# A change to a kernel

A Trainium2 kernel in Tile. Each change is traced through the code before it is run; then its result is given, and at the end why.

## The inputs

From the reference program:

~~~python
D_MODEL = 1024
BATCH = 1
SEQ = 1024
DEPTH = 2
CHUNK = 64
Q_BLOCK = 128
FOX_HEADS = 8
FOX_HEAD_DIM = 64
FOX_WIDTH = FOX_HEADS * FOX_HEAD_DIM
POOL_WINDOWS = (2, 4, 8, 16)
POOL_GROUPS = len(POOL_WINDOWS)
POOL_WIDTH = D_MODEL - FOX_WIDTH
POOL_GROUP_DIM = POOL_WIDTH // POOL_GROUPS
EVEN_IN_WIDTH = 3 * FOX_WIDTH + FOX_HEADS + POOL_WIDTH
LRU_WIDTH = D_MODEL
LRU_HEADS = 4
LRU_HEAD_DIM = LRU_WIDTH // LRU_HEADS
CONV_WIDTH = 4
LRU_C = 8.0
D_FF = -(-8 * D_MODEL // (3 * 256)) * 256
RMS_EPS = 1e-6
DEPTH_2 = 1
MLSTM_HEADS = 4
MLSTM_WIDTH = D_MODEL
MLSTM_HEAD_DIM = MLSTM_WIDTH // MLSTM_HEADS
MLSTM_CHUNK = 128
S5_WIDTH = D_MODEL // 2
S5_GROUP = 16
S5_GROUPS = S5_WIDTH // S5_GROUP
S5_STATE = 64
DT_MIN = 0.001
DT_MAX = 0.1
N_BRANCHES = 2
NORM_EPS = 1e-6
IN_TOTAL = 3 * MLSTM_WIDTH + 2 * MLSTM_HEADS + 2 * S5_WIDTH + N_BRANCHES * D_MODEL
_first_inputs = second_inputs
_narrow_inputs = second_inputs
_drawn_inputs = setup_inputs
def setup_inputs(seed=0):
    out = dict(first_inputs(seed))
    for name, value in second_inputs(seed + 1).items():
        if name != "x":
            out[name + "_2"] = value
    return out
def setup_inputs(seed=0):
    import zlib
    import numpy as np
    out = dict(_drawn_inputs(seed))
    spreads = {}
    factors = {'od_b_a': 22.238, 'od_b_x': 8.0, 'b_i_2': 3.681, 'b_glu_2': 2.885}
    for name, (base, spread) in spreads.items():
        noise = np.random.default_rng([zlib.crc32(name.encode()), seed]).standard_normal(out[name].shape)
        drawn = base * np.exp(spread * noise) if base else spread * noise
        out[name] = __import__('jax').numpy.asarray(drawn.astype(out[name].dtype))
    for name, factor in factors.items():
        out[name] = (out[name] * factor).astype(out[name].dtype)
    return out
~~~

## The kernel

This version passes the check below. Parts that the changes do not touch are left out, as marked.

~~~python
from contextlib import ExitStack
from itertools import chain
import numpy as np
import concourse.bass as bass
import concourse.tile as tile
from concourse import mybir
from concourse._compat import with_exitstack
from concourse.masks import make_identity
F32 = mybir.dt.float32
F32R = mybir.dt.float32r
I32 = mybir.dt.int32
BF16 = mybir.dt.bfloat16
AF = mybir.ActivationFunctionType
ALU = mybir.AluOpType
AX = mybir.AxisListType
PSUM = bass.MemoryType.PSUM
D = 1024
NT = 8
T = 512
NH = 2
FFT = 22
EPS = 1e-6
NEG = -1e30
GATE, UP, DOWN = 0, 22, 0
PI = 3.141592653589793
MAGIC = 12582912.0
def f(ap):
    return ap.bitcast(F32)
class Pair:
    def __init__(self, hi, lo):
        self.t = hi, lo
    def __getitem__(self, key):
        assert key[0] == slice(None)
        t = self.t[key[1]]
        return t[(slice(None),) + key[2:]] if len(key) > 2 else t
class Weights:
    def __init__(self, parts, q=4, k0=0):
        self.parts, self.q, self.k0 = parts, q, k0
    def h(self, k):
        k += self.k0
        return self.parts[k // self.q][:, 0, k % self.q]
    def l(self, k):
        k += self.k0
        return self.parts[k // self.q][:, 1, k % self.q]
    def part(self, k0):
        return Weights(self.parts, self.q, self.k0 + k0)
class Model:
    def __init__(self, ctx, tc, io, slots=27, nt2=18):
        self.tc, self.nc, self.io = tc, tc.nc, io
        nc = self.nc
        P = lambda name, bufs=1, **k: ctx.enter_context(tc.tile_pool(name=name, bufs=bufs, **k))
# ... lines 52 to 57 left out
        self.ident = c.tile([128, 128], F32, name="ident")
        make_identity(nc, self.ident)
        self.ones2 = c.tile([128, 2], F32, name="ones2")
        nc.vector.memset(self.ones2, 1.0)
        self.pv = c.tile([128, io["pv"].shape[1]], F32, name="pvt")
# ... lines 63 to 67 left out
    held, turns = (), 0
    def store(self, dst, t):
        self.held = list(self.held) + [(self.turns + 12, dst, t)]
    def flush(self, upto=1 << 30):
        while self.held and self.held[0][0] <= upto:
            _, dst, t = self.held.pop(0)
            self.nc.sync.dma_start(dst, t)
    def tick(self, n=1):
        self.turns += 1
        self.flush(self.turns)
        for e in list(self.bg):
            e[2] += n * e[1]
            while e[2] >= 1:
                e[2] -= 1
                if next(e[0], self) is self:
                    self.bg.remove(e)
                    break
    spread = 1
    def etick(self, n=1):
        if not self.spread:
            self.tick(n)
    def drain(self, g=None):
        if g is None:
            while self.bg:
                self.tick()
            return
        for _ in g:
            pass
        self.bg = [e for e in self.bg if e[0] is not g]
    def start(self, g, rate=1):
        self.bg = list(self.bg) + [[g, rate, 0]]
        return g
    def setup(self):
        pass
    def col(self, name, k, n=1):
        o = self.io["pvmap"][name] + k
        return self.pv[:, o:o + n]
    def _t(self, shape, dt, tag, bufs, name):
        return self.p.tile(list(shape), dt, tag=tag, bufs=bufs, name=name)
    def t4(self, name, shape=(128, 2, T), dt=F32R):
        return self._t(shape, dt, "t4", self.nslots, name)
    def t2(self, name, shape=(128, T), dt=F32):
        return self._t(shape, dt, "t2", self.nt2, name)
    def pair(self, name):
        return Pair(self.t2(name, dt=F32R), self.t2(name, dt=F32R))
    def small(self, name, shape, dt=F32, bufs=2):
        return self._t(shape, dt, name, bufs, name)
    def ps(self, name, shape=(128, T), dt=F32):
        return self.pp.tile(list(shape), dt, tag="ps", bufs=3, name=name)
    def pa(self, name, shape=(128, T), dt=F32):
        return self.pp.tile(list(shape), dt, tag="pa", bufs=3, name=name)
    def pn(self, name, shape=(128, T), dt=F32):
        return self.pp.tile(list(shape), dt, tag="pn", bufs=2, name=name)
    ahead = 90
    def early(self, n):
        return self.tc.high_priority(offset=n)
    def wraw(self, src):
        nk = src.shape[1]
        with self.early(self.ahead):
            raw = self.p.tile([128, 8, 128], F32, tag="raw", bufs=3, name="raw")[:, :nk]
            self.nc.sync.dma_start(raw, src)
        return raw
    def wsplit(self, raw, first=False):
        nc = self.nc
        nk = raw.shape[1]
        with self.early(self.ahead):
            sp = self.p.tile([128, 2, 4, 128], F32R, tag="wsp", bufs=8, name="wsp")[:, :, :nk]
            if first:
                nc.gpsimd.tensor_scalar(sp[:, 0], raw, 1.0, 0.0, ALU.mult, ALU.add)
            else:
                nc.scalar.activation(sp[:, 0], raw, AF.Copy)
        with self.early(self.ahead):
            nc.vector.tensor_tensor(sp[:, 1], raw, f(sp[:, 0]), ALU.subtract)
        return sp
    def wtile(self, src, first=False):
        raw = self.wraw(src)
        return Weights([self.wsplit(raw[:, k:min(k + 4, src.shape[1])], first) for k in range(0, src.shape[1], 4)])
    def wquad(self, s0, s1, rest=False):
        G = self.nc.gpsimd
# ... lines 147 to 150 left out
        def split(n, raw):
            w[n] = Weights([self.wsplit(raw)], q)
        if not rest:
            split("a11", r0[:, lo])
        with self.early(self.ahead):
            t = self.p.tile([128, 8, 128], F32, tag="wss", bufs=1, name="wss")
            G.tensor_tensor(t[:, lo], r1[:, lo], r1[:, hi], ALU.add)
        with self.early(self.ahead):
            G.tensor_tensor(t[:, hi], t[:, lo], r0[:, lo], ALU.subtract)
        with self.early(self.ahead):
            t4 = self.p.tile([128, 4, 128], F32, tag="ws1", bufs=1, name="ws1")[:, :q]
            G.tensor_tensor(t4, r0[:, hi], t[:, hi], ALU.subtract)
        with self.early(self.ahead):
            G.tensor_tensor(r1[:, lo], r0[:, lo], r1[:, lo], ALU.subtract)
        split("s1", t[:, lo])
# ... lines 166 to 172 left out
    def wpair(self, arr, c, ks=slice(None)):
        return [self.wtile(arr[2 * c + i][:, ks]) for i in range(2)]
    def mm3(self, ps, sp, xs, wk0=0, order=None, part=(0, None), bg=0):
        nc = self.nc
        order = order or range(len(xs))
        for i, k in list(enumerate(order))[slice(*part)]:
            h, l = sp.h(wk0 + k), sp.l(wk0 + k)
            nc.tensor.matmul(ps, h, xs[k][:, 0], start=i == 0, stop=False)
            nc.tensor.matmul(ps, h, xs[k][:, 1], start=False, stop=False)
            nc.tensor.matmul(ps, l, xs[k][:, 0], start=False, stop=i == len(xs) - 1)
            if bg and self.spread:
                self.tick(bg / len(xs))
    def split(self, src, name, scale=1.0, dst=None, low=None):
        nc = self.nc
        t = dst if dst is not None else self.t4(name)
        nc.scalar.activation(t[:, 0], src, AF.Copy, scale=scale)
        if isinstance(scale, float) and scale == 1.0:
            (low or nc.vector).tensor_tensor(t[:, 1], src, f(t[:, 0]), ALU.subtract)
        else:
            nc.vector.scalar_tensor_tensor(t[:, 1], src, scale, f(t[:, 0]), ALU.mult, ALU.subtract)
        return t
    def fetch(self, srcs, ahead=3):
        srcs, q = list(srcs), []
        self.flush()
        for i in range(len(srcs)):
            while len(q) < min(i + 1 + ahead, len(srcs)):
                t = self.t2("xt")
                self.nc.sync.dma_start(t, srcs[len(q)])
                q.append(t)
            yield q[i]
    def sumsq_step(self, acc, src):
        nc = self.nc
        q = self.t2("sq")
        nc.scalar.activation(q, src, AF.Square)
        if acc is not None:
            nc.vector.tensor_tensor(q, q, acc, ALU.add)
        return q
    def colsum(self, ss):
        pst = self.pn("sst")
        ss = ss if isinstance(ss, list) else [ss]
        n = len(ss)
        for i, s in enumerate(ss):
            for b in range(4):
                self.nc.tensor.matmul(pst[:, 2 * b:2 * b + 2], s[:, 128 * b:128 * b + 128], self.ones2, start=n == 1 or i + b == 0, stop=n == 1 or i + b == n + 2)
        return pst
    def rstd(self, ss, inv_n, eps=None, pool=False):
        with self.early(-20):
            return self._rstd(ss, inv_n, eps, pool)
# ... lines 221 to 232 left out
        for _ in range(3):
# ... lines 234 to 242 left out
    def bcast(self, r):
        pb = self.pn("rb")
        for b in range(4):
            self.nc.tensor.transpose(pb[:, 128 * b:128 * b + 128], r[:, b:b + 1].to_broadcast([128, 128]), self.ident)
        return pb
    def norm_steps(self, h, gname, gi, out, keep=None):
        nc = self.nc
        pb = self.bcast(self.r[h])
        for k, t in enumerate(self.fetch(self.x[h][:NT])):
            nc.vector.scalar_tensor_tensor(t, t, self.col(gname, gi * NT + k), pb, ALU.mult, ALU.mult)
            if keep:
                self.store(keep[k], t)
            out.append(self.split(t, "xs", low=nc.vector if k % 2 else nc.gpsimd))
            yield
    def stats_steps(self, h):
        ss = None
        for k in range(NT):
            t = self.t2("xt")
            self.nc.sync.dma_start(t, self.x[h][k])
            ss = self.sumsq_step(ss, t)
            yield
        yield
        self.r[h] = self.rstd(ss, 1.0 / D)
        yield
    def first_loads(self, h, wsrc):
        w, ts = [], []
        for k in range(NT + 2):
            if k in (0, 5, 8, 9):
                w.append(self.wtile(wsrc[len(w)], True))
            if k < NT:
                ts.append(self.t2("xf"))
                self.nc.sync.dma_start(ts[k], self.x[h][k])
        return w, ts
    def first_raw(self, ts, gname, gi):
        nc = self.nc
        out, ss = [], None
# ... lines 279 to 293 left out
    def first_norm(self, ts, rb, gname, gi, out):
        nc = self.nc
        for k in range(NT):
            t = ts[k]
            nc.vector.scalar_tensor_tensor(t, t, self.col(gname, gi * NT + k), rb, ALU.mult, ALU.mult)
            out.append(self.split(t, "xs", low=nc.vector if k % 2 else nc.gpsimd))
            yield
    def finish_steps(self, h, m, ss, gname, gi, dst=None, last=False, pool=False):
# ... lines 302 to 306 left out
        yield
        rs = self.rstd(ss, 1.0 / D)
        yield
        pb = self.bcast(rs)
        s2, new, done = None, dst or self.xres[h], []
        def stored(s2):
            k, t = done.pop()
            nc.sync.dma_start(new[k], t)
            return s2 if dst is not None else self.sumsq_step(s2, t)
        for k in range(NT):
            mf = m[k // 2][:, k % 2]
            nc.vector.scalar_tensor_tensor(mf, mf, self.col(gname, gi * NT + k), pb, ALU.mult, ALU.mult)
            if k or not last:
                t = next(xin)
            (nc.gpsimd if (last or pool) and k % 2 == 0 else nc.vector).tensor_tensor(t, t, mf, ALU.add)
            if last:
                nc.sync.dma_start(new[k], t)
            else:
                if k:
                    s2 = stored(s2)
                done.append((k, t))
            yield
        if not last:
            s2 = stored(s2)
        self.x[h] = new
        if dst is None:
            yield
            self.r[h] = self.rstd(s2, 1.0 / D)
    def finish(self, *a, rate=1, **k):
        self.fin = self.start(self.finish_steps(*a, **k), rate)
    def finished(self):
        self.drain(self.fin)
    def proj_begin(self, w, xs, order, g, n=1):
        out = []
        for c in range(n):
            out.append((self.ps("po"), self.wtile(w[c])))
            for i in range(NT - 1):
                self.mm3(*out[c], xs, order=order, part=(i, i + 1))
                if i % n == 0:
                    next(g, None)
        self.drain(g)
        return out
    def proj_out(self, w, xs, order=None, begun=(), last=False):
        nc = self.nc
        m, ss = [], None
        for c in range(8):
            if c % 2 == 0:
                m.append(self.t4("m", dt=F32))
            mt = m[-1][:, c % 2]
            ps, sp = begun[c] if c < len(begun) else (self.ps("po"), self.wtile(w[c]))
            self.mm3(ps, sp, xs, order=order, part=(-1 if c < len(begun) else 0, None), bg=1)
            if last and c == 7:
                ss = [ss, self.sumsq_step(None, ps)]
            nc.scalar.activation(mt, ps, AF.Copy)
            if not (last and c == 7):
                ss = self.sumsq_step(ss, mt)
        return m, ss
    def sum_steps(self, load, q, B):
        nc = self.nc
        have = "b11" in B
        names = ("b11", "b21", "b22", "t1", "t2", "t3", "t4")
        for n in names:
            B.setdefault(n, [])
        for k in range(q):
            a, b = load(k, 0), load(k, 1)
            yield
            c, d = load(q + k, 0), load(q + k, 1)
            yield
            t = self.t2("s1")
            nc.vector.tensor_tensor(t, b, a, ALU.subtract)
            if not have:
                B["b11"].append(self.split(a, "b11"))
            B["t1"].append(self.split(t, "st1"))
            nc.vector.tensor_tensor(b, d, b, ALU.subtract)
            yield
            B["b22"].append(self.split(d, "b22", low=nc.gpsimd))
            nc.vector.tensor_tensor(d, d, t, ALU.subtract)
            B["t2"].append(self.split(d, "st2"))
            yield
            B["t3"].append(self.split(b, "st3"))
            if not have:
                B["b21"].append(self.split(c, "b21"))
            nc.vector.tensor_tensor(c, c, d, ALU.subtract)
            B["t4"].append(self.split(c, "st4", dst=self.pair("st4") if k == q - 1 else None))
            yield
    def prod(self, ps, w, xs, start, bg):
        nc = self.nc
        n = len(xs)
        for k in range(n):
            h, l = w.h(k), w.l(k)
            nc.tensor.matmul(ps, h, xs[k][:, 0], start=start and k == 0, stop=False, skip_group_check=not start)
            nc.tensor.matmul(ps, h, xs[k][:, 1], start=False, stop=False, skip_group_check=not start)
            nc.tensor.matmul(ps, l, xs[k][:, 0], start=False, stop=k == n - 1, skip_group_check=not start)
            self.tick(bg / n)
    def quad(self, w, B, sink, bank, m1=None, bg=0.3):
        nc = self.nc
        Y, Z, X = bank("qy"), bank("qz"), bank("qx")
        rest = m1 is not None
        cp = lambda o, i: nc.scalar.activation(o, i, AF.Copy)
        if not rest:
            self.prod(Y, w["a11"], B["b11"], True, bg)
            m1 = self.t2("qm1")
            cp(m1, Y)
        self.prod(Z, w["s1"], B["t1"], True, bg)
        v5 = self.t2("qv5")
        cp(v5, Z)
        self.prod(Y, w["s2"], B["t2"], rest, bg)
        u2 = self.t2("qu2")
        if rest:
            nc.vector.tensor_tensor(u2, Y, m1, ALU.add)
        else:
            cp(u2, Y)
        self.prod(Z, w["s4"], B["b22"], False, bg)
        sink(0, 1, Z, u2)
        self.prod(Y, w["s3"], B["t3"], False, bg)
        u3 = self.t2("qu3")
        if rest:
            nc.vector.tensor_tensor(u3, Y, m1, ALU.add)
        else:
            cp(u3, Y)
        nc.gpsimd.tensor_tensor(v5, v5, u3, ALU.add)
        sink(1, 1, v5, None)
        if rest:
            self.prod(X, w["a22"], B["t4"], True, bg)
            sink(1, 0, X, u3)
        else:
            self.prod(X, w["a12"], B["b21"], True, bg)
            sink(0, 0, X, m1)
            self.prod(Y, w["a22"], B["t4"], False, bg)
            sink(1, 0, Y, None)
    def norm_keep(self, h, gname, gi, B, keep):
        nc = self.nc
        pb = self.bcast(self.r[h])
        B["b11"], B["b21"] = [], []
        for k, t in enumerate(self.fetch(self.x[h][:NT])):
            nc.vector.scalar_tensor_tensor(t, t, self.col(gname, gi * NT + k), pb, ALU.mult, ALU.mult)
            self.store(keep[k], t)
            B["b11" if k < NT // 2 else "b21"].append(self.split(t, "xs", low=nc.vector if k % 2 else nc.gpsimd))
            yield
    def ffn_sums(self, gname, gi, B, keep):
        nc = self.nc
        pb = self.bcast(self.r[1])
        got = self.fetch([(keep if h == 0 else self.x[h])[k + j] for k in range(NT // 2) for j in (0, NT // 2) for h in range(2)])
        def load(k, h):
            t = next(got)
            if h:
                nc.vector.scalar_tensor_tensor(t, t, self.col(gname, gi * NT + k), pb, ALU.mult, ALU.mult)
            return t
        yield from self.sum_steps(load, NT // 2, B)
    def ffn_first(self, l, j, B, st):
        nc, io = self.nc, self.io
        xs = B["b11"] + B["b21"]
        ps, w = [], []
        for i, a in enumerate((io["wg"], io["wu"])):
            w.append(self.wtile(a[l, j]))
            ps.append(self.ps("pf"))
            self.prod(ps[i], w[i], xs[:4], True, 1)
            m1 = self.t2("m1")
            nc.scalar.activation(m1, ps[i], AF.Copy)
            self.store(self.m1d[j + i], m1)
        for i in range(2):
            self.prod(ps[i], w[i].part(4), xs[4:], False, 1)
            if i == 0:
                th = self.t2("th")
                nc.scalar.activation(th, ps[0], AF.Tanh, scale=0.5)
                nc.vector.scalar_tensor_tensor(th, th, 1.0, ps[0], ALU.add, ALU.mult)
        nc.vector.tensor_tensor(th, th, ps[1], ALU.mult)
        self.store(self.hidd[0][j], th)
    def ffn_quad(self, l, j, B, rest):
        nc, io = self.nc, self.io
        g = {}
        def whole(a, b):
            if b is None:
                return a
            t = self.t2("qt")
            nc.vector.tensor_tensor(t, a, b, ALU.add)
            return t
        def gate(i, h, a, b):
            a = whole(a, b)
            t = g[i, h] = self.t2("th")
            nc.scalar.activation(t, a, AF.Tanh, scale=0.5)
            nc.vector.scalar_tensor_tensor(t, t, 1.0, a, ALU.add, ALU.mult)
        def up(i, h, a, b):
            t = g[i, h]
            nc.vector.tensor_tensor(t, whole(a, b), t, ALU.mult)
            self.store(self.hidd[h][j + i], t)
        for i, (a, sink) in enumerate(((io["wg"], gate), (io["wu"], up))):
            m1 = None
            if rest:
                m1 = self.t2("m1")
                self.flush()
                nc.sync.dma_start(m1, self.m1d[j + i])
            self.quad(self.wquad(a[l, j], a[l, j + 1], rest), B, sink, self.pa if i else self.ps, m1)
    def hid_steps(self, h, out):
        for t in self.fetch(self.hidd[h]):
            out.append(self.split(t, "hid", 0.5))
            yield
    def ffn_down(self, l, h, hid, n0=0):
        nc = self.nc
        m, ss = [], None
        for c in range(8):
            if c % 2 == 0:
                m.append(self.t4("m", dt=F32))
            mt = m[-1][:, c % 2]
            ps = self.ps("pd")
            for k0 in range(0, FFT, 8):
                n = min(8, FFT - k0)
                sp = self.wtile(self.io["wd"][l, c][:, k0:k0 + n])
                for k in range(n):
                    h_, l_, x = sp.h(k), sp.l(k), hid[k0 + k]
                    nc.tensor.matmul(ps, h_, x[:, 0], start=k0 + k == 0, stop=False)
                    nc.tensor.matmul(ps, h_, x[:, 1], start=False, stop=False)
                    nc.tensor.matmul(ps, l_, x[:, 0], start=False, stop=k0 + k == FFT - 1)
                    self.tick(1 / 8)
            nc.scalar.activation(mt, ps, AF.Copy)
            ss = self.sumsq_step(ss, mt)
        return m, ss
    def ffn(self, l, B, keep, pre, hook, beside, F, done=0):
        self.ahead = 90
        n = FFT // 2
        for j in range(n - F + done, n):
            if j == n - F + done + 3:
                self.finished()
                nb = self.start(self.ffn_sums(*pre, B, keep), 5.2 / (F - done - 3))
            self.ffn_first(l, 2 * j, B, None)
        self.drain(nb)
        self.ahead = 150
        hid = [], []
        for j in range(n):
            if j == n - 1:
                nb = self.start(self.hid_steps(0, hid[0]), 3.0)
            self.ffn_quad(l, 2 * j, B, j >= n - F)
        self.flush()
        self.drain(nb)
        self.ahead = 90
        bg = self.start(*beside)
        m, ss = self.ffn_down(l, 0, hid[0])
        hid[0].clear()
        nb = self.start(self.hid_steps(1, hid[1]), 3.0)
        self.drain(nb)
        self.finish(0, m, ss, "ffn_post_g", l)
        nb = self.start(chain(self.after(self.fin), hook()), 1.0)
        m, ss = self.ffn_down(l, 1, hid[1])
        self.drain(nb)
        self.drain(bg)
        self.finish(1, m, ss, "ffn_post_g", l, rate=1 if l else 0.85)
    def after(self, g):
        while any(e[0] is g for e in self.bg):
            yield
    def log1p_exp(self, x, shape):
        nc = self.nc
        e = self.small("lpe", shape)
        nc.vector.scalar_tensor_tensor(e, x, -1.0, x, ALU.mult, ALU.max)
        nc.scalar.activation(e, e, AF.Exp, scale=-1.0)
        z = self.small("lpz", shape)
        nc.vector.tensor_scalar(z, e, 2.0, None, ALU.add)
        nc.vector.reciprocal(z, z)
        nc.vector.tensor_tensor(z, z, e, ALU.mult)
        u = self.small("lpu", shape)
        nc.vector.tensor_tensor(u, z, z, ALU.mult)
        p = self.small("lpp", shape)
        nc.vector.tensor_scalar(p, u, 1.0 / 19, None, ALU.mult)
        for c in (17, 15, 13, 11, 9, 7, 5, 3):
            nc.vector.scalar_tensor_tensor(p, p, 1.0 / c, u, ALU.add, ALU.mult)
        nc.vector.scalar_tensor_tensor(p, p, 1.0, z, ALU.add, ALU.mult)
        nc.vector.tensor_scalar(p, p, 2.0, None, ALU.mult)
        return p
    def setup_l1(self):
        nc, c = self.nc, self.cp
        lam = self.col("od_lam", 0, NT)
        sp = self.log1p_exp(lam, [128, NT])
        neg = self.small("sln", [128, NT])
        nc.vector.tensor_scalar(neg, lam, -1.0, 0.0, ALU.mult, ALU.max)
        self.sp4 = c.tile([128, NT], F32, name="sp4")
        self.nsp4 = c.tile([128, NT], F32, name="nsp4")
        self.hba = c.tile([128, NT], F32, name="hba")
        self.hbx = c.tile([128, NT], F32, name="hbx")
        nc.vector.tensor_tensor(neg, neg, sp, ALU.add)
        nc.vector.tensor_scalar(self.sp4, neg, 4.0, None, ALU.mult)
        nc.vector.tensor_scalar(self.nsp4, neg, -4.0, None, ALU.mult)
        nc.vector.tensor_scalar(self.hba, self.col("od_b_a", 0, NT), 0.5, None, ALU.mult)
        nc.vector.tensor_scalar(self.hbx, self.col("od_b_x", 0, NT), 0.5, None, ALU.mult)
        self.l1_halo = c.tile([128, NT, 3], F32, name="l1h")
        self.l1_carry = c.tile([128, NT], F32, name="l1c")
    def conv4(self, ps, wname, bname, k, halo, first, last, name):
        nc = self.nc
        w = lambda i: self.col(wname, i * NT + k)
        y = self.t2(name)
        nc.scalar.activation(y, ps, AF.Identity, scale=w(3), bias=self.col(bname, k))
        for i in range(3):
            s = 3 - i
            nc.vector.scalar_tensor_tensor(y[:, s:], ps[:, :T - s], w(i), y[:, s:], ALU.mult, ALU.add)
            if not first:
                nc.vector.scalar_tensor_tensor(y[:, :s], halo[:, i:], w(i), y[:, :s], ALU.mult, ALU.add)
        if not last:
            nc.vector.tensor_copy(halo, ps[:, T - 3:])
        return y
    def gelu2(self, ps, name, shape=(128, T)):
        nc = self.nc
        t = self.t2(name, shape)
        nc.scalar.activation(t, ps, AF.Square)
        nc.gpsimd.tensor_scalar(t, t, 0.044715, 1.0, ALU.mult, ALU.add)
        nc.vector.tensor_tensor(t, t, ps, ALU.mult)
        nc.scalar.activation(t, t, AF.Tanh, scale=0.7978845608028654)
        nc.vector.scalar_tensor_tensor(t, t, 1.0, ps, ALU.add, ALU.mult)
        return t
    def odd_conv(self, xs, h, hd, st):
        st["xc"], st["xcs"] = [], []
        for i, sp in enumerate(self.wpair(self.io["od_in"], 4 + hd)):
            k = 2 * hd + i
            ps = self.ps("pxr")
            self.mm3(ps, sp, xs, bg=1)
            y = self.conv4(ps, "od_conv_w", "od_conv_b", k, self.l1_halo[:, k], h == 0, h == NH - 1, "xc")
            st["xc"].append(y)
            st["xcs"].append(self.split(y, "xcs"))
            self.etick()
    def odd_gate(self, xs, hd, st):
        st["gl"] = []
        for sp in self.wpair(self.io["od_in"], hd):
            pg = self.ps("pg")
            self.mm3(pg, sp, xs, bg=1)
            st["gl"].append(self.gelu2(pg, "gl"))
            self.etick()
    def odd_rec(self, h, hd, st, out):
        nc = self.nc
        xc, xcs = st["xc"], st["xcs"]
        wax = self.wpair(self.io["od_ax"], hd)
        e = self.t4("re", dt=F32)
        a, ty = [], []
        for i in range(2):
            k = 2 * hd + i
            pr = self.pa("pr")
            self.mm3(pr, wax[i], xcs, wk0=0, bg=0.5)
            a.append(self.t2("ra"))
            nc.scalar.activation(a[i], pr, AF.Tanh, scale=0.5, bias=self.hba[:, k:k + 1])
            s4, n4 = self.sp4[:, k:k + 1], self.nsp4[:, k:k + 1]
            ty.append(self.t2("rt"))
            nc.scalar.activation(ty[i], a[i], AF.Tanh, scale=s4, bias=s4)
            nc.scalar.activation(a[i], a[i], AF.Exp, scale=n4, bias=n4)
            nc.scalar.activation(e[:, i], a[i], AF.Square)
            nc.vector.scalar_tensor_tensor(e[:, i], e[:, i], 1.0, ty[i], ALU.add, ALU.mult)
            pi = self.pa("pi")
            self.mm3(pi, wax[i], xcs, wk0=2, bg=0.5)
            nc.scalar.activation(ty[i], pi, AF.Tanh, scale=0.5, bias=self.hbx[:, k:k + 1])
            nc.vector.scalar_tensor_tensor(ty[i], ty[i], 1.0, xc[i], ALU.add, ALU.mult)
            self.etick()
        nc.scalar.activation(e, e, AF.Sqrt, scale=0.0625)
        for i in range(2):
            k = 2 * hd + i
            nc.vector.tensor_tensor(ty[i], ty[i], e[:, i], ALU.mult)
            nc.vector.tensor_tensor_scan(a[i], a[i], ty[i], 0.0 if h == 0 else self.l1_carry[:, k:k + 1], ALU.mult, ALU.add)
            if h < NH - 1:
                nc.vector.tensor_copy(self.l1_carry[:, k:k + 1], a[i][:, T - 1:])
            t = st["gl"][i]
            nc.vector.tensor_tensor(t, t, a[i], ALU.mult)
            out.append(self.split(t, "yo", low=nc.gpsimd))
    def setup_l0(self):
        nc, c = self.nc, self.cp
        self.ident_bf = c.tile([128, 128], BF16, name="ident_bf")
        nc.vector.tensor_copy(self.ident_bf, self.ident)
        self.twice = c.tile([16, 8], F32, name="twice")
        nc.vector.tensor_tensor(self.twice, self.ident[:16, 0:8], self.ident[:16, 8:16], ALU.add)
        self.mt = c.tile([128, 512], BF16, name="mask_t")
        nc.vector.memset(self.mt, 0.0)
        ms = self.t2("mask_f", [128, 128])
        nc.vector.memset(ms, 0.0)
        nc.gpsimd.affine_select(ms, ms, pattern=[[-1, 128]], compare_op=ALU.is_ge, fill=NEG, base=0, channel_multiplier=1)
        nc.vector.tensor_copy(self.mt[:, 384:], ms)
        ms = self.t2("mask_f", [128, 128])
        nc.vector.memset(ms, 0.0)
        nc.gpsimd.affine_select(ms, ms, pattern=[[1, 128]], compare_op=ALU.is_ge, fill=NEG, base=0, channel_multiplier=-1)
        self.ms = c.tile([128, 128], BF16, name="mask_s")
        nc.vector.tensor_copy(self.ms, ms)
        self.pcnt = c.tile([128, 4, 16], F32, name="pcnt")
        for g in range(4):
            w = 2 << g
            for t in range(w):
                nc.gpsimd.memset(self.pcnt[:, g, t:t + 1], 1.0 / (t + 1))
        self.phalo = c.tile([128, 4, 16], F32, name="phalo")
        self.sums = c.tile([33, T], F32, name="sums")
        nc.vector.memset(self.sums, 0.0)
        self.f_carry = c.tile([8, 1], F32, name="f_carry")
        self.kvd = [[[self.dp.tile([128, 512 if i == 3 else 1024], F32, name=f"kvd{h}_{g}_{i}") for i in range(4)] for g in range(4)] for h in range(NH - 1)]
        self.xsd = [self.dp.tile([128, NT, 2, T], F32, name=f"xsd{h}") for h in range(NH)]
        self.cd = self.dp.tile([8, 2, NH * T], F32, name="cd")
    def xs_store(self, xs, h):
        for k in range(NT):
            self.nc.sync.dma_start(self.xsd[h][:, k], f(xs[k]))
    def xs_load(self, h):
        out = []
        for k in range(NT):
            t = self.t4("xs")
            self.nc.sync.dma_start(f(t), self.xsd[h][:, k])
            out.append(t)
        return out
    def wcols(self, src, name, nk=8, n=8):
        nc = self.nc
        raw = self.small(name + "r", [128, nk, n])
        nc.sync.dma_start(raw, src)
        sp = self.small(name, [128, nk, 2, n], F32R)
        nc.scalar.activation(sp[:, :, 0], raw, AF.Copy)
        nc.vector.tensor_tensor(sp[:, :, 1], raw, f(sp[:, :, 0]), ALU.subtract)
        return sp
    def log_sigmoid(self, x, shape):
        nc = self.nc
        l = self.log1p_exp(x, shape)
        nc.vector.scalar_tensor_tensor(l, x, 0.0, l, ALU.min, ALU.subtract)
        return l
    def rows8(self, xs, w, bias):
        nc = self.nc
        sp = self.wcols(w, "w8")
        pf = self.pn("pf")
        for k in range(NT):
            h = sp[:, k].rearrange("p l n -> p (l n)")
            nc.tensor.matmul(pf[:16], h, xs[k][:, 0], start=k == 0, stop=False)
            nc.tensor.matmul(pf[:16], h, xs[k][:, 1], start=False, stop=k == NT - 1)
        fs = self.t2("fs")
        nc.scalar.activation(fs[:16], pf[:16], AF.Identity, bias=bias)
        pt = self.pn("pft")
        for b in range(4):
            nc.tensor.matmul(pt[:, 8 * b:8 * b + 8], fs[:16, 128 * b:128 * b + 128], self.twice, start=True, stop=True)
        x = self.small("fx", [128, 32])
        nc.vector.tensor_copy(x, pt[:, :32])
        return x
    def forget(self, xs, h):
        nc = self.nc
        x = self.rows8(xs, self.io["ev_f"], self.col("ev_b_f", 0)[:16])
        lf = self.log_sigmoid(x, [128, 32])
        yield
        pc = self.pn("pc")
        for b in range(4):
            nc.tensor.transpose(pc[:8, 128 * b:128 * b + 128], lf[:, 8 * b:8 * b + 8], self.ident)
        cs = self.t2("cs")
        nc.vector.tensor_tensor_scan(cs[:8], self.ones2[:8, :1].to_broadcast([8, T]), pc[:8], 0.0 if h == 0 else self.f_carry, ALU.mult, ALU.add)
        if h < NH - 1:
# ... lines 742 to 747 left out
    def attn_proj(self, xs, g, ws=None, rb=None):
        nc, io = self.nc, self.io
        def unit(i, name):
            ps = self.ps(name)
            self.mm3(ps, ws[i] if ws else self.wtile(io["ev_in"][(4, 0, 8)[i] + g]), xs, bg=1)
            if rb is None:
                return ps
            t = self.t2("un")
            nc.vector.tensor_tensor(t, ps, rb, ALU.mult)
            return t
        ps = unit(0, "pk")
        K, Q = [], []
# ... lines 760 to 769 left out
        ps = unit(1, "pq")
# ... lines 771 to 780 left out
        ps = unit(2, "pv")
# ... lines 782 to 788 left out
    def flat(i, t):
        return f(t).rearrange("p a b -> p (a b)" if i < 2 else "p a l d -> p (a l d)" if i == 2 else "p a d -> p (a d)")
    def vtiles(self):
        return [self.t4("v", [128, 8, 2, 64]), self.t2("vlo", [128, 8, 64], F32R)]
    def attn_load(self, g, h):
        KV = []
        for hh in range(h):
            t = [self.t4("kl"), self.t4("kl")] + self.vtiles()
            for i in range(4):
                self.nc.sync.dma_start(self.flat(i, t[i]), self.kvd[hh][g][i])
            KV.append((t[:2], t[2:]))
        return KV
    def attn(self, g, h, qkv, KV, out):
# ... lines 802 to 818 left out
        def top(e, b):
            mx = mxs[e]
            for ch in range(h + 1):
# ... lines 822 to 826 left out
                else:
                    junk = self.small("junk", [128, T], BF16, bufs=1)
                    nc.vector.tensor_tensor_reduce(out=junk[:, :w], in0=pm[:, :w], in1=self.mt[:, T - w:], op0=ALU.add, op1=ALU.max,
                                                   scale=1.0, scalar=NEG, accum_out=mx[:, ch, b:b + 1])
            if b < 3:
# ... lines 832 to 844 left out
        of = self.t2("of")
        for e in range(2):
            po, todo = self.pn("pout"), []
            def weigh(j, t0, P, v, a):
                vh, vl = (t[:, a] for t in v)
                vh = vh.rearrange("p a d -> p (a d)")
                nc.tensor.matmul(po[:, t0:], vh, P[:, 0], start=j == 0, stop=False)
                nc.tensor.matmul(po[:64, t0:], vl, P[:, 0], start=False, stop=False)
                nc.tensor.matmul(po[:, t0:], vh, P[:, 1], start=False, stop=j == n - 1)
            for j in range(n):
# ... lines 855 to 866 left out
                P = self.t4("P")[:, :, :w]
# ... lines 868 to 879 left out
        yield
        pd = self.pn("sd", [128, 4, 2])
        for b in range(4):
            nc.tensor.matmul(pd[:, b], self.sums[:, 128 * b:128 * b + 128], self.ident[:33, 0:33:32], start=True, stop=True)
        den = self.small("aden", [128, 8])
        nc.vector.reciprocal(den, pd.rearrange("p b e -> p (b e)"))
        wide = self.t2("adw", [128, 8, 64])
        nc.vector.tensor_copy(wide, den.unsqueeze(2).to_broadcast([128, 8, 64]))
# ... lines 888 to 895 left out
    def pool_in(self, xs, h, g, w0=None, rb=None):
        nc, io = self.nc, self.io
        w = 2 << g
        ps = self.ps("pu")
        self.mm3(ps, w0 or self.wtile(io["ev_in"][12 + g]), xs, bg=1)
        u = self.t4("u", [128, T + 16], F32)
        if h == 0:
# ... lines 903 to 919 left out
        def done():
            if h == 0:
                nc.vector.tensor_tensor(s[:, 16:16 + w], s[:, 16:16 + w], self.pcnt[:, g, :w], ALU.mult)
                nc.vector.tensor_scalar(s[:, 16 + w:], s[:, 16 + w:], 1.0 / w, None, ALU.mult)
                nc.vector.tensor_tensor(s[:, 16:], s[:, 16:], u[:, 16:], ALU.subtract)
            else:
                nc.vector.scalar_tensor_tensor(s[:, 16:], s[:, 16:], 1.0 / w, u[:, 16:], ALU.mult, ALU.subtract)
            return self.split(s[:, 16:], "pl")
        return done
    def pool_out(self, pls, out):
        nc = self.nc
        pw = self.wtile(self.io["ev_pw"])
        for g in range(4):
            pp = self.pa("pp")
            self.mm3(pp, pw, [pls[g]], wk0=g)
            out[4 + g] = self.split(pp, "pout", self.col("ev_pool_scale", g))
            yield
    TA = 20.0
    def layer0(self, emit, side):
        nc, io = self.nc, self.io
# ... lines 940 to 957 left out
        for h in range(NH):
            y, pls = [None] * NT, [None if h else pl0] + [None] * 3
            for g in range(4):
                if g < 3:
                    self.drain(prev)
                KV = self.attn_load(g, h)
# ... lines 964 to 999 left out
    def setup_b2(self):
        nc, c = self.nc, self.cp
        self.hskip = c.tile([128, NT], F32, name="hskip")
        self.hhg = c.tile([128, NT], F32, name="hhg")
        self.hbglu = c.tile([128, 4], F32, name="hbglu")
        for t, n, w in ((self.hskip, "skip_a_2", 8), (self.hhg, "head_g_2", 8), (self.hbglu, "b_glu_2", 4)):
            nc.vector.tensor_scalar(t, self.col(n, 0, w), 0.5, None, ALU.mult)
        self.c_halo = c.tile([128, NT, 3], F32, name="c_halo")
        self.m_carry = c.tile([4, 1], F32, name="m_carry")
        self.ncol = c.tile([128, 4, 2, 2], F32, name="ncol")
        self.halfpi = c.tile([128, 1], F32, name="halfpi")
# ... lines 1011 to 1023 left out
        self.rho4 = c.tile([128, 16], F32, name="rho4")
    def exp_acc(self, x):
        nc = self.nc
        S = [128, 16]
# ... lines 1028 to 1047 left out
    def cmul(self, o, a, b, tmp, eng=None):
        e = eng or self.nc.vector
        e.tensor_tensor(tmp[0], a[0], b[0], ALU.mult)
        e.tensor_tensor(tmp[1], a[1], b[1], ALU.mult)
        e.tensor_tensor(tmp[0], tmp[0], tmp[1], ALU.subtract)
        e.tensor_tensor(tmp[1], a[0], b[1], ALU.mult)
        e.tensor_tensor(o[1], a[1], b[0], ALU.mult)
        e.tensor_tensor(o[1], o[1], tmp[1], ALU.add)
        e.tensor_copy(o[0], tmp[0])
    def s5_tables(self):
        nc, io = self.nc, self.io
        S = [128, 16]
        V, G = nc.vector, nc.gpsimd
# ... lines 1061 to 1064 left out
        def sm(n):
            i = self.s5n[n] = len(self.s5n)
            return big[i // 32][:, i % 32]
        lr, li, ld = (self.col(n, 0, 16) for n in ("s5_lr", "s5_li", "s5_ld"))
        dt = yield from self.exp_acc(ld)
        t0, t1 = sm("t0"), sm("t1")
        V.tensor_tensor(t0, lr, dt, ALU.mult)
        yield
        mag = yield from self.exp_acc(t0)
        yield
        ang = sm("ang")
        V.tensor_tensor(ang, li, dt, ALU.mult)
        V.tensor_scalar(t0, ang, 1.0 / (2 * PI), MAGIC, ALU.mult, ALU.add)
        V.tensor_scalar(t0, t0, MAGIC, None, ALU.subtract)
# ... lines 1079 to 1100 left out
        E = [(et[:, 2 * k], et[:, 2 * k + 1]) for k in range(8)]
# ... lines 1102 to 1133 left out
        R = self.p.tile([128, 2, 2, 256], F32, tag="wss", bufs=1, name="s5R")
        tp = self.p.tile([128, 2, 2, 128], F32, tag="ws1", bufs=1, name="s5rt")
        for g0 in range(0, 16, 2):
# ... lines 1137 to 1153 left out
            yield
        for t, d in zip(big, self.s5c):
            nc.sync.dma_start(d, t)
    def s5_tables2(self):
        nc, io = self.nc, self.io
        V, G = nc.vector, nc.gpsimd
        big = [self.t2("s5c", [128, 32, 16]) for _ in range(2)]
        for t, d in zip(big, self.s5c):
            nc.sync.dma_start(t, d)
        at = lambda n: big[self.s5n[n] // 32][:, self.s5n[n] % 32]
# ... lines 1164 to 1176 left out
        GT = 4
        bc = lambda t, g0: t[:, g0:g0 + GT].unsqueeze(2).to_broadcast([128, GT, 16])
        for g0 in range(0, 16, GT):
            B = self.t2("s5B", [128, 4, GT, 16])
            nc.sync.dma_start(B, io["s5_bc"][:, :, g0:g0 + GT])
            W = self.t2("s5W", [128, 2, GT, 4, 16])
            X = [self.t2("s5E", [128, GT, 5, 16]) for _ in range(2)]
# ... lines 1184 to 1234 left out
    def s5_in(self, xs, h):
        nc, io = self.nc, self.io
        for c in range(2):
            for i, sp in enumerate(self.wpair(io["w2_in"], 12 + c)):
                ps = self.ps("pub")
                self.mm3(ps, sp, xs, bg=3)
                v = ps.rearrange("p (b j) -> p j b", j=4)
                u = self.t4("ub", [128, 2, 4, 128])
                nc.scalar.activation(u[:, 0], v, AF.Copy)
                nc.vector.tensor_tensor(u[:, 1], v, f(u[:, 0]), ALU.subtract)
                nc.sync.dma_start(self.ubd[2 * c + i][:, :, :, 128 * h:128 * h + 128], f(u))
                self.etick(3)
    def s5_main(self):
        nc = self.nc
        V, G = nc.vector, nc.gpsimd
        for gt in range(16):
            k, q = gt // 4, 32 * (gt % 4)
            UW = self.t4("s5UW", [128, 2, 512])
            U = UW[:, 0].rearrange("p (l b) -> p l b", l=2)
            W = UW[:, 1].rearrange("p (c l m) -> p c l m", c=2, l=2)
            RM = self.t4("s5RM", [128, 2, 2, 256], F32)
# ... lines 1256 to 1287 left out
            OK = self.t4("s5OK", [128, 2, 512])
            O = OK[:, 0].rearrange("p (c l m) -> p c l m", c=2, l=2)
            K = OK[:, 1, :256].rearrange("p (l m) -> p l m", l=2)
# ... lines 1291 to 1308 left out
    def mgates(self, xs, h):
        nc = self.nc
        V = nc.vector
# ... lines 1312 to 1327 left out
        A = self.t2("mA")
        V.tensor_tensor(A[:4], pi[:4], cb[:4], ALU.subtract)
        M = self.t2("mM")
# ... lines 1331 to 1355 left out
        for i, sp in enumerate(self.wpair(self.io["w2_in"], hd)):
# ... lines 1357 to 1370 left out
    def mout(self, xs, hd, st):
        st["o"] = []
        for sp in self.wpair(self.io["w2_in"], 8 + hd):
            ps = self.ps("mpo")
            self.mm3(ps, sp, xs, bg=1)
            th = self.t2("mto")
            self.nc.scalar.activation(th, ps, AF.Tanh, scale=0.5)
            st["o"].append(th)
            self.etick()
    def mz(self, xs, hd, st):
        st["z"] = []
        for sp in self.wpair(self.io["w2_in"], 4 + hd):
            ps = self.ps("mpz")
            self.mm3(ps, sp, xs, bg=1)
            th = self.t2("mtz")
            self.nc.scalar.activation(th, ps, AF.Tanh, scale=0.5)
            self.nc.vector.scalar_tensor_tensor(th, th, 1.0, ps, ALU.add, ALU.mult)
            st["z"].append(th)
            self.etick()
    def mattn(self, h, hd, st):
        nc, io = self.nc, self.io
# ... lines 1392 to 1397 left out
        if h:
# ... lines 1399 to 1401 left out
            C = self.t4("mC", [128, 2, 2, 256])
# ... lines 1403 to 1428 left out
        def turned(src, p, name):
            pt = self.pa(name, [128, 2, 256])
            for b in range(2):
                for i in range(2):
                    s = 256 * p + 128 * b
                    nc.tensor.transpose(pt[:, b, 128 * i:128 * i + 128], src[i][:, s:s + 128], self.ident)
            return pt
# ... lines 1436 to 1482 left out
        if not h:
            C = self.t4("mCw", [128, 2, 2, 256])
# ... lines 1485 to 1501 left out
        hn, ss = [], None
        for d in range(2):
# ... lines 1504 to 1518 left out
            hn.append(t)
            ss = self.sumsq_step(ss, t)
            yield
        pd = self.pn("mpd", [128, 4, 2])
        for b in range(4):
            s = slice(128 * b, 128 * b + 128)
            mm(pd[:, b], acc[:, s], self.ones2, start=True, stop=True)
        w = self.small("mw", [128, 4])
        nc.scalar.activation(w, pd[:, :, 0], AF.Abs)
        V.tensor_tensor(w, w, em[:, :, hd], ALU.max)
        V.tensor_tensor(w, w, w, ALU.mult)
# ... lines 1530 to 1544 left out
        def sink(i, h, a, b):
            if b is not None:
                t = self.t2("qt")
                nc.vector.tensor_tensor(t, a, b, ALU.add)
                a = t
            t = self.t2("lt")
            nc.scalar.activation(t, a, AF.Tanh, scale=0.5)
            if c < 32:
                nc.vector.scalar_tensor_tensor(t, t, 1.0, a, ALU.add, ALU.mult)
            self.store(self.lated[h][c + i], t)
        return sink
    def late_firsts(self, cs, xs):
        nc = self.nc
        ps, w = [], []
        for c in cs:
            w.append(self.wtile(self.io["w2_in"][c]))
            ps.append(self.ps("pl"))
            self.prod(ps[-1], w[-1], xs[:4], True, 1)
            m1 = self.t2("m1")
            nc.scalar.activation(m1, ps[-1], AF.Copy)
            self.store(self.m1l[c], m1)
        for c, p, v in zip(cs, ps, w):
            self.prod(p, v.part(4), xs[4:], False, 1)
            self.late_sink(c)(0, 0, p, None)
    def late_rest(self, c, B):
        m1 = self.t2("m1")
        self.flush()
        self.nc.sync.dma_start(m1, self.m1l[c])
        w = self.io["w2_in"]
        self.quad(self.wquad(w[c], w[c + 1], True), B, self.late_sink(c), self.pa if c % 4 else self.ps, m1)
    def late(self, c, h):
        t = self.t2("lu")
        self.nc.sync.dma_start(t, self.lated[h][c])
        return t
# ... lines 1579 to 1594 left out
    def merge(self, h, prep, yn, ys, oa):
        nc, io = self.nc, self.io
        V = nc.vector
# ... lines 1598 to 1612 left out
        for c in range(4):
            pr = [self.late(32 + 2 * c + i, h) for i in range(2)]
            for t, sp in zip(pr, self.wpair(io["w2_ao"], c)):
                pa = self.ps("pya")
                self.mm3(pa, sp, oa, bg=0.5)
# ... lines 1618 to 1628 left out
    TH = 19.0
    def block2(self, xsA, norm, dst):
        io = self.io
# ... lines 1632 to 1665 left out
        B = {"b11": x0[:4], "b21": x0[4:]}
# ... lines 1667 to 1671 left out
        self.drain()
        self.ahead = 150
        pre = [[], [], []], [[], [], []]
        for c in range(28, 48, 2):
# ... lines 1676 to 1678 left out
        self.drain(nb)
        self.ahead = 90
        nb = self.start(self.merge_prep(1, *pre[1]), 2)
        mg = self.merge(1, nb, *pre[1])
        nb = self.start(self.merge_prep(0, *pre[0]), 2.5)
        m, ss = self.proj_out(io["w2_o"], mg)
# ... lines 1685 to 1687 left out
        m, ss = self.proj_out(io["w2_o"], mg, last=True)
# ... lines 1689 to 1691 left out
    def run(self, out):
        io = self.io
# ... lines 1694 to 1696 left out
        B, keep = [{}, {}], [[self.dp.tile([128, T], F32, name=f"keep{l}_{k}") for k in range(NT)] for l in range(2)]
        self.hidd = [[self.dp.tile([128, T], F32, name=f"hidd{h}_{j}") for j in range(FFT)] for h in range(NH)]
        self.kept = [[self.dp.tile([128, T], F32, name=f"kept{h}_{k}") for k in range(NT)] for h in range(NH)]
        self.lated = [{c: self.dp.tile([128, T], F32, name=f"lated{h}_{c}") for c in range(28, 48)} for h in range(NH)]
        self.m1l = {c: self.dp.tile([128, T], F32, name=f"m1l{c}") for c in range(28, 48, 2)}
        self.m1d = [self.dp.tile([128, T], F32, name=f"m1d{j}") for j in range(FFT)]
        def side():
            nb = self.start(self.norm_keep(0, "ffn_pre_g", 0, B[0], keep[0]))
            self.tick(1)
            self.drain(nb)
            self.ffn_first(0, FFT - 18, B[0], None)
        def hook(gname, gi, keep=None):
            def steps():
                xs[0] = []
                yield from self.norm_steps(0, gname, gi, xs[0], keep)
            return steps
        self.ahead = 90
        self.layer0(lambda h, *m: self.finish(h, *m, "mix_post_g", 0, rate=1 + 0.25 * h, pool=h == 1), side)
        self.ffn(0, B[0], keep[0], ("ffn_pre_g", 0), hook("mix_pre_g", 1), (self.s5_tables(), 2.6), 9, 1)
        self.ahead = 90
        y, st = [[], []], {}
        for h in range(NH):
# ... lines 1719 to 1736 left out
        self.drain(nb)
        self.ahead = 90
        self.ffn(1, B[1], keep[1], ("ffn_pre_g", 1), hook("norm_pre_g_2", 0, self.kept[0]), (self.s5_tables2(), 2.6), 9)
        self.ahead = 90
        self.block2(xs[0], lambda o: self.norm_steps(1, "norm_pre_g_2", 0, o, self.kept[1]), part(out))
@with_exitstack
def tile_model(ctx: ExitStack, tc: tile.TileContext, io, out):
    net = Model(ctx, tc, io)
    net.setup_l0()
    net.run(out)
def _blocks(w, c=128):
    k, n = w.shape
    return np.ascontiguousarray(w.reshape(k // 128, 128, n // c, c).transpose(2, 1, 0, 3))
def _pack(vecs):
    cols, m, o = [], {}, 0
    for name, v in vecs:
        a = np.asarray(v).reshape(-1, 128).T
        cols.append(a); m[name] = o; o += a.shape[1]
    return np.ascontiguousarray(np.concatenate(cols, 1)), m
def _layout(i):
# ... lines 1757 to 1759 left out
    V = [(n, a[n]) for n in ("mix_pre_g", "mix_post_g", "ffn_pre_g", "ffn_post_g", "ev_pool_scale", "od_conv_w", "od_conv_b", "od_b_a", "od_b_x", "od_lam",
# ... lines 1761 to 1765 left out
    cols = {"s5_lr": sl(a["lam_re_2"][0]), "s5_li": sl(a["lam_im_2"][0]), "s5_ld": sl(np.repeat(a["log_dt_2"][0][:, None], 64, 1)),
            "s5_d": np.tile(a["D_skip_2"][0].reshape(16, 32).T, (4, 1))}
# ... lines 1768 to 1770 left out
    st = np.stack
    o["wg"] = st([_blocks(w) for w in a["ffn_w_gate"]]); o["wu"] = st([_blocks(w) for w in a["ffn_w_up"]]); o["wd"] = st([_blocks(w) for w in a["ffn_w_down"]])
    e = a["ev_w_in"][0]
    o["ev_in"] = _blocks(np.concatenate([e[:, :1536], e[:, 1544:]], 1)); o["ev_f"] = _blocks(e[:, 1536:1544], 8)[0]
# ... lines 1775 to 1783 left out
def kernel(**inputs):
# ... lines 1785 to 1789 left out
    arrays, io = {}, {"pvmap": pvmap}
    for name, a in lay.items():
        arrays[f"in_{name}_dram"] = a
        io[name] = nc.dram_tensor(f"in_{name}_dram", a.shape, mybir.dt.from_np(a.dtype), kind="ExternalInput").ap()
    out = nc.dram_tensor("out_0_dram", (D, NH * T), F32, kind="ExternalOutput").ap()
# ... lines 1795 to 1799 left out
~~~

## The check

Each version is built for the chip and then run in the instruction-level simulator with its race detector on. The run must end, and the outputs must be finite and agree with the reference within bounds. A version can fail by a data race, a semaphore race, a deadlock, NaN or inf, wrong values, a read of memory that it has not written, or a refusal by the build. The simulator fills memory that was never written with NaN and refuses most reads of bytes that still belong to an earlier tile. Tile gives a tile its slot at its first write; tiles of one tag take their slots in the order in which the code first writes them, while other ready work may be reordered; a deadlock over slots is found when the kernel is built.

## Change 1, to the kernel above

~~~diff
--- before.py
+++ after.py
@@ -504,22 +504,25 @@
     def ffn_down(self, l, h, hid, n0=0):
         nc = self.nc
         m, ss = [], None
-        for c in range(8):
+        for c, u in ((0, 2), (2, 2), (4, 2), (6, 2)) if h == 0 else [(0, 2)] + [(c, 1) for c in range(2, 8)]:
             if c % 2 == 0:
                 m.append(self.t4("m", dt=F32))
-            mt = m[-1][:, c % 2]
-            ps = self.ps("pd")
+            ps = [self.ps("pd") for _ in range(u)]
             for k0 in range(0, FFT, 8):
                 n = min(8, FFT - k0)
-                sp = self.wtile(self.io["wd"][l, c][:, k0:k0 + n])
+                sp = [self.wtile(self.io["wd"][l, c + i][:, k0:k0 + n]) for i in range(u)]
                 for k in range(n):
-                    h_, l_, x = sp.h(k), sp.l(k), hid[k0 + k]
-                    nc.tensor.matmul(ps, h_, x[:, 0], start=k0 + k == 0, stop=False)
-                    nc.tensor.matmul(ps, h_, x[:, 1], start=False, stop=False)
-                    nc.tensor.matmul(ps, l_, x[:, 0], start=False, stop=k0 + k == FFT - 1)
-                    self.tick(1 / 8)
-            nc.scalar.activation(mt, ps, AF.Copy)
-            ss = self.sumsq_step(ss, mt)
+                    x = hid[k0 + k]
+                    for p, w in zip(ps, sp):
+                        h_, l_ = w.h(k), w.l(k)
+                        nc.tensor.matmul(p, h_, x[:, 0], start=k0 + k == 0, stop=False)
+                        nc.tensor.matmul(p, h_, x[:, 1], start=False, stop=False)
+                        nc.tensor.matmul(p, l_, x[:, 0], start=False, stop=k0 + k == FFT - 1)
+                    self.tick(u / 8)
+            for i in range(u):
+                mt = m[-1][:, (c + i) % 2]
+                nc.scalar.activation(mt, ps[i], AF.Copy)
+                ss = self.sumsq_step(ss, mt)
         return m, ss
     def ffn(self, l, B, keep, pre, hook, beside, F, done=0):
         self.ahead = 90
~~~

### Trace

1. The diff has one hunk, in `ffn_down`.
   - The loop header becomes (0,2),(2,2),(4,2),(6,2) for h == 0, and (0,2),(2,1),…,(7,1) for h == 1.
   - `ps` becomes a list of `u` tiles of tag "ps" (bufs=3).
   - `sp` becomes a list of `u` calls to `wtile`, touching "raw" (3 slots) and "wsp" (8 slots).
   - Matmuls of two output blocks alternate per k.
   - `tick(1/8)` becomes `tick(u/8)`.
   - The copy and `sumsq_step` run `u` times after the k loops, into `m[-1][:, (c + i) % 2]`. Tags "t4" and "t2" are touched.

2. Are all eight blocks produced once, in the right half? For h == 0, c=0 appends m[0] and writes halves 0 and 1. c=2, 4 and 6 do the same for m[1], m[2] and m[3].
   For h == 1, c=0 with u=2 fills both halves of m[0]. c=2 appends m[1] and writes half 0. c=3 appends nothing and writes `(3 + 0) % 2` = 1 of m[1]. c=6 and c=7 fill m[3]. The consumer `m[k // 2][:, k % 2]` finds block k. The conditional expression binds over the whole tuple and over the whole list sum, so both arms are sequences of pairs. Closed.

3. Weights. `self.io["wd"][l, c + i][:, k0:k0 + n]` reaches c + i = 7 at most, with eight blocks in D = 1024. For k0=0 and 8, n=8 and two parts of 4. For k0=16, n=6 and parts of 4 and 2. `h(5)` gives parts[1], index 1, which is inside 2. `x = hid[k0 + k]` ends at hid[21]. The name `w` in the zip shadows nothing used later. Closed.

4. Accumulation groups. Two groups are open at once: do they clear each other's has_written bits? A [128, 512] F32 tile is 2048 bytes, one whole bank, and "ps" 3 + "pa" 3 + "pn" 2 makes 8 banks. Two live tiles therefore sit in different banks. The Trainium skill's PSUM page limits a clear by first_mm to the bank holding the output. `start=k0 + k == 0` fires once per group, on its first `h_` matmul at k0=k=0, and stop fires on the `l_` matmul at 21. The products per block and their order are unchanged, so the sums are the same numbers. Closed.

5. "ps" slots. First trip, h == 0: p0 takes slot 0, p1 takes slot 1. Second trip: p0' takes slot 2, and p1' needs slot 0, which is freed by the copy of block 0. That copy needs only finished matmuls and m[0]. p0' can start before it and the cycle does not close. Third trip: both wait on copies of trip one or two, again finished matmuls. For h == 1: slots 0 and 1, then c=2 takes slot 2, and c=3 waits for the copy of block 0. At most two are held by the code and three exist. Whether the left-out lines of `s5_tables` and `s5_tables2` take a "ps" tile is not shown; one transient tile would still have the third slot.

6. "raw" and "wsp". In code order a trip of k0 writes raw a, wsp a0, a1, raw b, wsp b0, b1. That makes 2 raws of 3 and 4 splits of 8. The next trip's four splits can fit beside the four being read. Raw a is released after its two splits read it, which depends on no matmul of the same trip beyond the "wsp" slots. "wsp" slots free in order as k passes 3 and then 7 (3 and 5 in the last trip). A trip needs at most 4 ≤ 8. Closed; only prefetch depth shrinks.

7. "t4" slots in h == 0. `hid[0]` holds 22 and m takes 4, so 26 of 27. The copies come later in code than before, so m[0] is first written after 5.5 units of tick instead of 2.75. That only shortens its life. Closed as far as the lines are printed.

8. "t4" in h == 1, the tight place. At the start live tiles are 22 of `hid[1]` and 4 of the old m, 26; new m[0] makes 27. New m[1] then needs an old m released by `finish_steps`. Does the pair reorder this? At the end of the pair 22 × 0.25 = 5.5 units have passed, the same as two singles of 2.75. So m[1], first written at the end of c=2 (8.25 units), stands where it stood before. By then finish steps k=0 and k=1 have been emitted: roughly two leading yields, then one per k, some lines left out. Their "t2" tiles come ahead of the squares of c=2, so old m[0] is freed without waiting on new m[1].

9. The hook's `xs` tiles. Finish ends near unit 12, then `norm_steps` splits one tile per unit, about 12 to 19. m[2] is first written at 13.75 and m[3] at 19.25. Count at the third xs: 22 + m[0..2] + 3 = 28, over 27. It must wait for a hid tile, released by c=7. c=6's copy into m[3] then queues behind the xs tiles. Can c=7 run? Its "ps" needs a slot while c=6 holds one; c=4's is free and c=5's copy goes to m[2], which has its slot. So c=7 issues and frees hid tiles in turn: five for the remaining xs over the limit, one more for the third, and one for m[3]. Since c=2..7 stay single in h == 1, this interleaving is unchanged from the version before the change.

10. Moved order in the first pair of h == 1. About five finish steps now precede the copy of block 0, where two did before. Do they need anything behind that copy? They read the old m, `ss` of h == 0, and fetched `xt` tiles; none reads new m or its squares. Their "t2" tiles now sit ahead of q(0). q(0) and q(1) follow. Closed.

11. Held stores. `self.turns` rises by one per call, so a pair gives 22 turns where two singles gave 44. Is a DRAM read now ahead of its store? `self.flush()` runs before `ffn_down`, and `fetch` flushes before it loads. The hook's `self.store(keep[k], t)` occurs after unit 12, in singles at 1/8, with the same spacing. No held entry is delayed across a read here.

12. Background rate. 0.25 × 2.6 = 0.65 per call against 0.325: totals match at block borders up to rounding, and `self.drain(bg)` still completes the generator. The tables use their own data; mere interleaving does not alter values, and Tile orders the accesses.

13. Operands. Matmul shapes, dtypes and memories are the same, copies still go PSUM to SBUF on ScalarE, and squares read `mt` after its copy. Nothing unwritten is read: each `mt` half is written by its own copy just before.

14. Weighing. Indices, banks and sums close. The riskiest new access is the second open "ps" tile, closed by `bufs=3` with one bank per tile. The next risk is slot order in h == 1, kept by the singles from c=2 on. The remaining doubt is what the left-out background lines allocate. The forecast is that the version passes.

Verdict before the run: it passes the check (chance of passing: 86 in 100).

### Result

The version passed the check.

## Why change 1 passed

A near version deadlocked:

~~~text
DeadlockException: Deadlock detected!
Tile xs_10708 (needed by I-10709, InstActivation from kernel.py::188) is waiting for a slot of tag 't4' of pool 'work' (bufs=27); all of that tag's slots are held by hid_9706, hid_9711, hid_9716, hid_9721, hid_9726, hid_9731, hid_9736, hid_9741, hid_9746, hid_9751, hid_9756, hid_9761, hid_9766, hid_9771, hid_9776, hid_9781, hid_9786, hid_9791, hid_9796, hid_9799, hid_9802, hid_9805, m_10175, m_9808, xs_10586, xs_10632, xs_10662.
Tile pd_10733 (needed by I-10753, InstMatmult from kernel.py::517) is waiting for a slot of tag 'ps' of pool 'psum' (bufs=3); all of that tag's slots are held by pd_10483, pd_10484, pd_10732.
[cut]
~~~

From that version to this one:

~~~diff
--- before.py
+++ after.py
@@ -505,10 +505,11 @@
         nc = self.nc
         m, ss = [], None
-        for c in range(0, 8, 2):
-            m.append(self.t4("m", dt=F32))
-            ps = [self.ps("pd") for _ in range(2)]
+        for c, u in ((0, 2), (2, 2), (4, 2), (6, 2)) if h == 0 else [(0, 2)] + [(c, 1) for c in range(2, 8)]:
+            if c % 2 == 0:
+                m.append(self.t4("m", dt=F32))
+            ps = [self.ps("pd") for _ in range(u)]
             for k0 in range(0, FFT, 8):
                 n = min(8, FFT - k0)
-                sp = [self.wtile(self.io["wd"][l, c + i][:, k0:k0 + n]) for i in range(2)]
+                sp = [self.wtile(self.io["wd"][l, c + i][:, k0:k0 + n]) for i in range(u)]
                 for k in range(n):
                     x = hid[k0 + k]
@@ -518,8 +519,9 @@
                         nc.tensor.matmul(p, h_, x[:, 1], start=False, stop=False)
                         nc.tensor.matmul(p, l_, x[:, 0], start=False, stop=k0 + k == FFT - 1)
-                    self.tick(2 / 8)
-            for i in range(2):
-                nc.scalar.activation(m[-1][:, i], ps[i], AF.Copy)
-                ss = self.sumsq_step(ss, m[-1][:, i])
+                    self.tick(u / 8)
+            for i in range(u):
+                mt = m[-1][:, (c + i) % 2]
+                nc.scalar.activation(mt, ps[i], AF.Copy)
+                ss = self.sumsq_step(ss, mt)
         return m, ss
     def ffn(self, l, B, keep, pre, hook, beside, F, done=0):
@@ -540,5 +542,5 @@
         self.flush()
         self.drain(nb)
-        self.ahead = 50
+        self.ahead = 90
         bg = self.start(*beside)
         m, ss = self.ffn_down(l, 0, hid[0])
~~~

The easiest place to break is `ffn_down` for h == 1, where the hook's `xs` tiles share the 27 "t4" slots with 22 `hid` tiles and the new `m` tiles. In the near version every block was paired. During its c=4 pair four `xs` tiles came before the first write of the third `m`: 22 + `m_9808` + `m_10175` + three `xs` = 27, and `xs_10708` waits. The third `m` queues behind it, so `pd_10483` and `pd_10484` (likely the c=4 pair) cannot be copied out. `pd_10732` takes the third "ps" slot and `pd_10733` gets none. The last pair's matmuls cannot finish, so no `hid` tile is released.

`[(0, 2)] + [(c, 1) for c in range(2, 8)]` prevents this. The third `m` is first written after c=4 alone, at 13.75 tick units instead of 16.5, ahead of most `xs` tiles. When the slots then fill, c=4 and c=5 can copy into an `m` that already has its slot. Only c=6's copy waits for the fourth `m`, so c=7 has a "ps" slot, runs, and frees `hid` tiles one by one.

The deciding rule, slots given in code order of first writes, comes from the stated check. The holders come from the message. That the third `m` waits behind `xs_10708` is inferred, since the message is cut and does not name it.

The diff between the two versions also sets `self.ahead` from 50 to 90. In the printed lines that value only sets the priority of the weight loads, splits and sums, which use no "t4" or "ps" tile, so it does not change the count above; no run separates it from the change of pairing.

On a chip. No chip run of this version is shown, and a pass in the simulator leaves that open.

The trace in hindsight. The forecast was right, and step 9 decided it: 22 + 3 + 3 = 28 over 27, with c=7 still able to run. Its seven tiles over the limit recount correctly (22 + 4 + 8 = 34).

Step 5 is false in "At most two are held by the code": its own sentence puts the first pair and c=2 in slots 0, 1 and 2, so three can be held. The near version's message shows all three held and a fourth tile wanted.

Steps 5, 7 and 8 leaned on left-out lines of `s5_tables`, `s5_tables2` and `finish_steps`. The pass settles that these do not close a slot cycle here. The trace did not add up "t2" slots; the pass settles that too.

To carry over. When output blocks are paired so that their copies come later, count at each first write which tiles of the shared tag come earlier in code order. Then check that the last block can still get its PSUM tile while those copies wait.
